# Convolution, feed-forward and routed mixture-of-experts trunk with layer norms

A Trainium2 kernel in Tile, and a series of changes to it. Each change is traced through the code, then its result is given.

The kernel takes 256 tokens of width 1024 through a convolution and feed-forward layer and then a layer of eight experts, with residuals and layer norms between them. Weights arrive by DMA in `raw` tiles; for 128-row blocks ScalarE copies a high part into `whi`, VectorE subtracts it into `wlo`, and TensorE adds three products, while smaller blocks read the raw tile directly. The expert part walks a list `plan` of gate, up and down items built from `STARTS`, and `later`, `frees` and `tick` place gathers, gate shaping, transposes and scatters between the weight halves, with at most four `mm` banks counted in `clock["banks"]`. Four further `acc` banks keep the down sums, and an expert's block that does not fit among them spills to SBUF. Tile slots, the data dependences of the code and, under `tc.manual_schedule()`, each engine's written order fix the order, and `over_capacity` handles tokens beyond `caps`.

## The inputs

The reference program's inputs, by name, type and shape:

~~~text
x: float32 [1, 256, 1024]
even_w_in: float32 [1, 1024, 1536]
even_conv_a_w: float32 [1, 31, 512]
even_conv_a_b: float32 [1, 512]
even_norm_a_g: float32 [1, 512]
even_norm_a_b: float32 [1, 512]
even_pool_w: float32 [1, 4, 128, 128]
even_pool_scale: float32 [1, 512]
even_w_out: float32 [1, 1024, 1024]
even_ln1_g: float32 [1, 1024]
even_ln1_b: float32 [1, 1024]
even_ffn_w_gate: float32 [1, 1024, 2816]
even_ffn_w_up: float32 [1, 1024, 2816]
even_ffn_w_down: float32 [1, 2816, 1024]
even_ln2_g: float32 [1, 1024]
even_ln2_b: float32 [1, 1024]
odd_w_in: float32 [1, 1024, 2560]
odd_conv_c_w: float32 [1, 3, 512]
odd_sgu_norm_g: float32 [1, 512]
odd_sgu_norm_b: float32 [1, 512]
odd_sgu_w: float32 [1, 4, 128, 128]
odd_sgu_b: float32 [1, 4, 128]
odd_w_out: float32 [1, 1024, 1024]
odd_ln1_g: float32 [1, 1024]
odd_ln1_b: float32 [1, 1024]
odd_router: float32 [1, 1024, 8]
odd_moe_w_gate: float32 [1, 8, 1024, 3584]
odd_moe_w_up: float32 [1, 8, 1024, 3584]
odd_moe_w_down: float32 [1, 8, 3584, 1024]
odd_ln2_g: float32 [1, 1024]
odd_ln2_b: float32 [1, 1024]
~~~

## The kernel

This version passes the check below. Parts that the changes do not touch are left out, as marked.

~~~python
from collections import deque
from contextlib import ExitStack
import concourse.bass as bass
import concourse.tile as tile
from concourse import mybir
from concourse._compat import with_exitstack
F32 = mybir.dt.float32
F32R = mybir.dt.float32r
I32 = mybir.dt.int32
U32 = mybir.dt.uint32
AF = mybir.ActivationFunctionType
OP = mybir.AluOpType
AX = mybir.AxisListType
PSUM = bass.MemoryType.PSUM
P = 128
T = 256
D = 1024
DB = D // P
FF = 2816
FE = 3584
NE = 8
ALPHA = 4.0 ** 0.25
EPS = 1e-5
WIN_TAPS = 31
E_TAPS = 6
LNS = ("even_ln1", "even_ln2", "odd_ln1")
RSQRT_SEED = 0x5F3759DF
HI_BUFS, LO_BUFS = 6, 5
LOOK_HI, LOOK_LO = 4, 3
RAW_BUFS = 8
WAIT = (6, 12, 6, 2)
CARRY = {(1, 0): 1, (1, 1): 2, (0, 0): 3, (0, 1): 3}
IF_AT = 7
CARRY_AT = 1
LAST_CUT = 2
AHEAD = {"ft": (0, 50), "fd": (20, 24), "fa": (2, 17), "fc": (3, 48), "fe": (7, 50), "fb": (8, 56), "f0": (9, 16), "f1": (10, 60)}
IN_HI, IN_LO = (15, 16, 17), (18, 19)
TAIL, TAIL_HI, TAIL_LO = 12, 2, 1
RANK_AT = 1
FILL = (5, 2, 5, 4)
PUMPS = (9, 9, 10, 6, 10)
PLAIN_B, PLAIN_Y = 0, 1
HOLD_EARLY, HOLD_FF = 1, 9
CUT_FF, CUT_GATE = 3, 6
FIRST_CUT = 1
WARM = (6, 0, 0)
FAST1, HI1, LO1 = True, 5, 4
ZL = (1, 3)
TURN_AT = (6, 6)
CAPS = (64, 160, 128, 128, 64, 64, 64, 64)
STARTS = ((0, 0), (2, 2), (6, 4), (1, 6), (4, 6), (5, 8), (3, 10), (7, 12))
FBLOCKS = ((0, 1024), (1024, 1024), (2048, 1024), (3072, 512))
class Halves:
    def __init__(self, tiles):
        self.tiles = tiles
    def __getitem__(self, at):
        p, k, f = at
        if isinstance(k, int):
            return self.tiles[k // 4][p, k % 4, f]
        q = k.start // 4
        return self.tiles[q][p, k.start - 4 * q:k.stop - 4 * q, f]
@with_exitstack
def tile_trunk(ctx: ExitStack, tc: tile.TileContext, a: dict, out: bass.AP, caps=CAPS, starts=STARTS,
               stop=None, dump=None):
    nc = tc.nc
    te, ve, se, pe_, sy = nc.tensor, nc.vector, nc.scalar, nc.gpsimd, nc.sync
    ctx.enter_context(tc.manual_schedule())
    consts = ctx.enter_context(tc.tile_pool(name="consts", bufs=1))
    rawp = ctx.enter_context(tc.tile_pool(name="rawp", bufs=RAW_BUFS))
    hip = ctx.enter_context(tc.tile_pool(name="hip", bufs=HI_BUFS))
    lop = ctx.enter_context(tc.tile_pool(name="lop", bufs=LO_BUFS))
    tok = ctx.enter_context(tc.tile_pool(name="tok", bufs=1))
    small = ctx.enter_context(tc.tile_pool(name="small", bufs=4))
    early = ExitStack()
    fx = ctx.enter_context(tc.tile_pool(name="fx", bufs=1, side="right"))
    big = early.enter_context(tc.tile_pool(name="big", bufs=1))
    lnp = early.enter_context(tc.tile_pool(name="lnp", bufs=1))
    psum = ctx.enter_context(tc.tile_pool(name="psum", bufs=4, space=PSUM))
    def bank(tag="mm"):
        return psum.tile([P, 512], F32, name=tag, tag=tag)
    def mm(o, lhsT, rhs, start, stop):
        te.matmul(o, lhsT, rhs, start=start, stop=stop)
# ... lines 83 to 85 left out
    def cols_chunk(w, c0):
        chunks.append((lambda: w[:, c0:c0 + 256].rearrange("(k p) f -> p k f", p=P), DB, 256))
    def rows_chunk(w, r0):
        chunks.append((lambda: w[r0:r0 + 256, :].rearrange("(k p) f -> p k f", p=P), 2, D))
    def block_chunk(w, r0, c0):
        chunks.append((lambda: w[r0:r0 + 512, c0:c0 + 512].rearrange("(k p) f -> p k f", p=P), 4, 512))
    def raw_half(n):
        c, h = divmod(n, 2)
        src, k, f = chunks[c]
        if c in ahead and ahead[c] in ("whi", "wlo"):
            if c not in raws:
                pool = hip if ahead[c] == "whi" else lop
                raws[c] = [pool.tile([P, k // 2, f], F32, name=ahead[c]) for _ in range(2)]
                for i, r in enumerate(raws[c]):
                    sy.dma_start(r, src()[:, i * k // 2:(i + 1) * k // 2, :])
            return raws[c][h]
        if c not in raws:
            tag = ahead.get(c, "raw")
            raws[c] = slot_pools[tag[:2]].tile([P, k, f], F32, name="raw", tag=tag)
            v = src()
            if c < FIRST_CUT:
                for i in range(2):
                    sy.dma_start(raws[c][:, :, i * P:(i + 1) * P], v[:, :, i * P:(i + 1) * P])
            elif c < len(chunks) - LAST_CUT:
                sy.dma_start(raws[c], v)
            else:
                for i in range(2):
                    sy.dma_start(raws[c][:, i * k // 2:(i + 1) * k // 2, :], v[:, i * k // 2:(i + 1) * k // 2, :])
        return raws[c][:, :, h * P:(h + 1) * P] if k == DB else raws[c][:, h * k // 2:(h + 1) * k // 2, :]
# ... lines 115 to 117 left out
    def prep(hi_to, lo_to):
        hi_to, lo_to = (min(v, 2 * len(chunks) - 1) for v in (hi_to, lo_to))
        while made["hi"] <= hi_to:
# ... lines 121 to 123 left out
            if n not in his and n not in plain:
                his[n] = hip.tile(list(r.shape), F32R, name="whi")
                se.activation(his[n], r, AF.Copy)
        while made["lo"] <= lo_to:
            n = made["lo"]
            made["lo"] += 1
            if n not in los and n not in plain:
                r = raw_half(n)
                los[n] = lop.tile(list(r.shape), F32R, name="wlo")
                ve.tensor_tensor(los[n], r, his[n].bitcast(F32), op=OP.subtract)
    def spare_half():
        if not spare:
            two = rawp.tile([P, 2, D], F32R, name="held", tag="raw")
            spare.extend((two[:, 0, :], two[:, 1, :]))
        return spare.pop(0)
# ... lines 139 to 156 left out
    def use_plain():
        n = state["use"]
        state["use"] = n + 1
        prep(n + LOOK_HI, n + LOOK_LO)
        return raw_half(n)
# ... lines 162 to 174 left out
    NFP = FF // 256
# ... lines 176 to 190 left out
    NFB = len(FBLOCKS)
    held_by = {"raw": [-1] * 8}
    held_by.update({tag: [-2] for tag in AHEAD})
    for c in range(max(c1 for _, c1 in AHEAD.values())):
        if c in IN_HI + IN_LO:
            continue
        tag = min((v[0], t) for t, v in held_by.items() if t == "raw" or AHEAD[t][0] <= c < AHEAD[t][1])[1]
        held_by[tag] = held_by[tag][1:] + [c]
        if tag != "raw":
            ahead[n_moe // 2 + c] = tag
    passes = [[(p, n - n0) for p, n0 in starts if 0 <= n - n0 < NFB] for n in range(max(n0 for _, n0 in starts) + NFB)]
    plan = []
    for n, g in enumerate(passes):
        gate = [("g", p, f) for p, f in g]
        up = [("u", p, f) for p, f in g]
        dn = [("d", p, f) for p, f in passes[n - 1]] if n else []
        plan += gate + (dn + up if len(g) > 1 else up + dn)
    plan += [("d", p, f) for p, f in passes[-1]]
    last = starts[-1][0]
    spills, kept = {}, []
    for p, n0 in starts:
        kept = [(m, k) for m, k in kept if m + NFB > n0]
        spills[p] = []
        for _, n in _blocks(caps[p]):
            k = 2 if n == P else 1
            spills[p].append(sum(v for _, v in kept) + k > 4)
            if not spills[p][-1]:
                kept.append((n0, k))
    if len(passes[-1]) == 1 and caps[last] < P:
        plan.insert(len(plan) - 2, plan.pop(len(plan) - 5))
    def expert(p, w, r0, nr, c0, ncol):
        def src():
            if p and p not in eid_reg:
                eid_reg[p] = sy.value_load(ctli[0:1, p:p + 1], min_val=0, max_val=NE - 1)
            if p == 0:
                v = w[0, r0:r0 + nr, c0:c0 + ncol]
            else:
                v = w[bass.ds(eid_reg[p], 1), r0:r0 + nr, c0:c0 + ncol].rearrange("o r f -> (o r) f")
            return v.rearrange("(k p) f -> p k f", p=P)
        chunks.append((src, nr // P, ncol))
    for what, p, f in plan:
        f0, nf = FBLOCKS[f]
        for h in range(nf // 256):
            if not any(n == P for _, n in _blocks(caps[p])):
                plain.update((2 * len(chunks), 2 * len(chunks) + 1))
            if what == "d":
# ... lines 237 to 243 left out
    def stay_warm(n, w, m=None):
        m = w[:, 0:512] if m is None else m
        b = bank("acc") if n else None
        for _ in range(n):
            mm(b[:, :m.shape[1]], w[:, 0:P], m, True, True)
    ev = ctx.enter_context(ExitStack())
    evp = ev.enter_context(tc.tile_pool(name="evp", bufs=1))
    lrow = evp.tile([48, P], F32, name="lrow")
    names = ("even_conv_a_b", "even_norm_a_g", "even_norm_a_b", "even_pool_scale")
    crow = evp.tile([124, P], F32, name="crow")
    vrow = evp.tile([28, P], F32, name="vrow")
    warm = consts.tile([P, 1], F32)
# ... lines 256 to 258 left out
    X = tok.tile([P, 2, D], F32, name="tok")
    for t in range(2):
        sy.dma_start(X[:, t, :], x_in[t * P:(t + 1) * P, :])
    ones = consts.tile([P, P], F32)
    ve.memset(ones, 1.0)
    ident = consts.tile([P, P], F32)
# ... lines 265 to 268 left out
    upper = consts.tile([P, P], F32)
    pe_.affine_select(upper, ones, pattern=[[1, P]], compare_op=OP.is_gt, fill=0.0, base=0,
                      channel_multiplier=-1)
    def bcast(src, n):
        return bass.AP(tensor=src.tensor, offset=src.offset, ap=[[0, P], [1, n]])
    def row_bcast(pool, src, n, name, tag=None):
        t = pool.tile([P, n], F32, name=name, tag=tag or name)
        pe_.dma_start(t, bcast(src, n))
        return t
    vecs = lnp.tile([P, 28], F32, name="vecs")
    convw = evp.tile([P, 124], F32, name="convw")
    lnv = consts.tile([P, 48], F32, name="lnv")
    def vec(n, j):
        i = 4 * names.index(n) + j
        return vecs[:, i:i + 1]
    def load_vecs():
        b = bank()
        te.transpose(b[:, 0:28], vrow, ident[:28, :28])
        te.transpose(b[:, 128:252], crow, ident[:124, :124])
        se.activation(vecs, b[:, 0:28], AF.Copy)
        se.activation(convw, b[:, 128:252], AF.Copy)
    def load_gains():
        b = bank("acc")
        te.transpose(b[:, 0:48], lrow, ident[:48, :48])
        se.activation(lnv, b[:, 0:48], AF.Copy)
    def split_T(src, dst, t):
        for q in range(2):
            b = bank()
            for k in range(4):
                te.transpose(b[:, k * P:(k + 1) * P], src[:, (4 * q + k) * P:(4 * q + k + 1) * P], ident)
            b3 = b.rearrange("p (k f) -> p k f", k=4)
            split(dst[:, 4 * q:4 * q + 4, t * P:(t + 1) * P], dst[:, 4 * q:4 * q + 4, T + t * P:T + (t + 1) * P],
                  b3)
# ... lines 302 to 357 left out
    def wm(o, lh, ll, wh, wl, start, stop):
        mm(o, lh, wh, start, False)
        mm(o, ll, wh, False, False)
        mm(o, lh, wl, False, stop)
    def split(dst_hi, dst_lo, y, scale=None):
        if scale is None:
            se.activation(dst_hi, y, AF.Copy)
            ve.tensor_tensor(dst_lo, y, dst_hi.bitcast(F32), op=OP.subtract)
        else:
            se.activation(dst_hi, y, AF.Copy, scale=scale)
            ve.scalar_tensor_tensor(dst_lo, y, scale, dst_hi.bitcast(F32), op0=OP.mult, op1=OP.subtract)
    def rstd_of(v):
        n = v.shape[1]
        def new(name):
            return small.tile([P, n], F32, name=f"{name}{n}", bufs=4 if n == 1 else 2)
        def times(y, h):
            u = new("ln_u")
            if n == 1:
                ve.tensor_scalar(u, y, y, h, op0=OP.mult, op1=OP.mult)
            else:
                ve.tensor_tensor(u, y, y, op=OP.mult)
                ve.tensor_tensor(u, u, h, op=OP.mult)
            return u
        e, y = new("ln_v"), new("ln_y")
        ve.tensor_scalar(e, v, EPS, None, op0=OP.add)
        ve.tensor_scalar(y.bitcast(I32), e.bitcast(I32), -0.5, float(RSQRT_SEED), op0=OP.mult, op1=OP.add)
        h = [new("ln_h") for _ in range(2)]
        for a_, f in zip(h, (-0.5, -1.6875)):
            ve.tensor_scalar(a_, e, f, None, op0=OP.mult)
        u, t, z, r = times(y, h[0]), new("ln_t"), new("ln_z"), new("ln_y")
        ve.scalar_tensor_tensor(t, u, 5.0 / 3.0, u, op0=OP.add, op1=OP.mult)
        ve.scalar_tensor_tensor(z, t, 1.25, y, op0=OP.add, op1=OP.mult)
        ve.scalar_tensor_tensor(r, times(z, h[1]), 2.25, z, op0=OP.add, op1=OP.mult)
        return r
    def aggregate(st):
        mv = small.tile([P, 2], F32, name="ln_mv", bufs=2)
        ve.bn_aggr(mv, st)
        return mv
    def half(h):
        return slice(h * 512, (h + 1) * 512)
    def stats(parts):
        st = small.tile([P, len(parts), 6], F32, name="ln_st")
        for i, s in enumerate(parts):
            ve.bn_stats(st[:, i, :], s)
        return aggregate(st)
    def residual(xres, acc, t, h, st):
        s = slice(h * 512, (h + 1) * 512)
        ve.scalar_tensor_tensor(xres[:, t, s], xres[:, t, s], ALPHA, acc, op0=OP.mult, op1=OP.add)
        ve.bn_stats(st[:, h, :], xres[:, t, s])
    quick = {}
    def unit(t, st, fast):
        r = X[:, t, :]
        quick.pop(t, None)
        mv = aggregate(st)
        off = small.tile([P, 1], F32, name="ln_off", bufs=2)
        if fast:
            ve.tensor_scalar(off, mv[:, 0:1], -1.0, None, op0=OP.mult)
            for h in range(2):
                s = slice(h * 512, (h + 1) * 512)
                se.activation(r[:, s], r[:, s], AF.Identity, bias=off)
            rs = rstd_of(mv[:, 1:2])
            diag = lnp.tile([P, P], F32, name="rstds", bufs=2)
            ve.tensor_scalar(diag, ident, rs, None, op0=OP.mult)
            quick[t] = diag, rs
            return
        rs = rstd_of(mv[:, 1:2])
        ve.tensor_scalar(off, mv[:, 0:1], rs, -1.0, op0=OP.mult, op1=OP.mult)
        for h in range(2):
            s = slice(h * 512, (h + 1) * 512)
            se.activation(r[:, s], r[:, s], AF.Identity, scale=rs, bias=off)
    def level(t):
        if t in quick:
            for h in range(2):
                r = X[:, t, half(h)]
                se.activation(r, r, AF.Copy, scale=quick[t][1])
    def affine(gb, t, h):
        r = X[:, t, half(h)]
        ve.tensor_tensor(r, r, gb[0][:, half(h)], op=OP.mult)
        ve.tensor_tensor(r, r, gb[1][:, half(h)], op=OP.add)
    def gains(which, rows):
        for i, w in enumerate(("_g", "_b")):
            pe_.dma_start(rows[:, i, :], bcast(a[which + w][0], D))
        return rows[:, 0, :], rows[:, 1, :]
    def residual_ln(acc, lhs, ws, which, turn, nxt, more, last=False):
        sts = [small.tile([P, 2, 6], F32, name="ln_st") for _ in range(2)]
# ... lines 443 to 445 left out
        def rows(t, upto):
            while left[t] and len(left[t]) > 2 * len(ws) - upto:
                h, i = left[t].pop(0)
                s = half(h)
                lh, ll = lhs(i, t)
                wm(acc[t][h], lh, ll, ws[i][0][:, 0, s], ws[i][1][:, 0, s], False, i == len(ws) - 1)
# ... lines 452 to 491 left out
        def lhs(i, t):
            return yT[:, ks[i], t * P:(t + 1) * P], yT[:, ks[i], T + t * P:T + (t + 1) * P]
# ... lines 494 to 513 left out
    m0 = evp.tile([P, 4, T], F32, name="m0")
    m1 = evp.tile([P, 4, P], F32, name="m1")
    ramp = evp.tile([P, 4, 16], F32, name="ramp", tag="prod", bufs=3)
# ... lines 517 to 523 left out
    xT = big.tile([P, DB, 2 * T], F32R, name="big")
# ... lines 525 to 528 left out
    gw = evp.tile([P, 4, P], F32, name="gw")
# ... lines 530 to 539 left out
    if PLAIN_B:
        x32 = rawp.tile([P, DB, T], F32, name="x32", tag="raw")
# ... lines 542 to 544 left out
    CP = WIN_TAPS - 1
    hc = evp.tile([P, 4, CP + T], F32, name="hc")
# ... lines 547 to 555 left out
    z = evp.tile([P, 4, T], F32, name="z")
    bg = deque()
    def pump(n):
        for _ in range(min(n, len(bg))):
            bg.popleft()()
    def tap(j, k):
        return hc[:, j, k:k + T], convw[:, 4 * k + j:4 * k + j + 1]
    held = [fx.tile([P, n, P], F32, name="diag", tag=tag) for n, tag in ((16, "ft"), (4 * E_TAPS - 16, "fd"))]
    def diag(j, k):
        n = E_TAPS * j + k
        return held[n // 16][:, n % 16, :]
# ... lines 567 to 574 left out
    def vtap(j, k):
        ve.scalar_tensor_tensor(z[:, j, :], *tap(j, k), z[:, j, :], op0=OP.mult, op1=OP.add)
# ... lines 577 to 586 left out
    for pair in range(2):
        for h in range(2):
            s = ws3(use())
            sig[h] = evp.tile([P, T], F32, name=f"sig{h}")
# ... lines 591 to 601 left out
    bt = evp.tile([P, 2, 512], F32, name="bt")
# ... lines 603 to 619 left out
    yT = Halves([fx.tile([P, 4, 2 * T], F32R, name=f"yT{q}", tag=f"f{q}") for q in range(2 - PLAIN_Y)])
    pooled = evp.tile([P, 4, T], F32, name="pooled")
# ... lines 622 to 633 left out
    yb = evp.tile([P, 4, T], F32, name="yb")
# ... lines 635 to 642 left out
    def conv_norm(i):
# ... lines 644 to 652 left out
        mv = small.tile([P, 2, 2], F32, name="ln_mv2", bufs=1)
        for t, b in enumerate(bs):
            st = small.tile([P, 1, 6], F32, name="ln_st1", bufs=2)
# ... lines 656 to 663 left out
    def conv_out(q):
# ... lines 665 to 669 left out
        for jj in range(2):
            j = 2 * q + jj
            s = evp.tile([P, T], F32, name="prod", bufs=3)
# ... lines 673 to 689 left out
    def dumped(which, *stacks):
        if stop == which:
            for st in stacks:
                st.close()
            for t in range(2):
                sy.dma_start(dump[t * P:(t + 1) * P, :], X[:, t, :])
        return stop == which
# ... lines 697 to 707 left out
    def ff_hidden(i, j, bg_, bu):
# ... lines 709 to 712 left out
        y = ffp.tile([P, 2 * T], F32R, name="ffh")
# ... lines 714 to 716 left out
    def ff_first(t, part):
        if t == part == 0:
            first.extend(use(4))
            firsts.extend(bank() for _ in range(4))
        for i in range(CUT_FF) if part == 0 else range(CUT_FF, 4):
            ws_tile(first[i], x1T, firsts[i], t)
    acc, lhs, ws = out_proj(yT, hook, yb if PLAIN_Y else None)
    ev.close()
    fe = ctx.enter_context(tc.tile_pool(name="fe", bufs=1, side="right"))
    evac.append(fe.tile([P, 2048], F32, name="evac", tag="fe"))
    evac.append(0)
    ffp = ffs.enter_context(tc.tile_pool(name="ffp", bufs=4))
    x1T = big.tile([P, DB, 2 * T], F32R, name="big")
    gb = gains("even_ln1", fx.tile([P, 2, D], F32, name="rows", tag="fd"))
# ... lines 731 to 750 left out
    def ff_lhs(i, t):
        y = hT[NFP - 2 + i // 2, i % 2]
        return y[:, t * P:(t + 1) * P], y[:, T + t * P:T + (t + 1) * P]
    ffs.close()
    fy = ctx.enter_context(tc.tile_pool(name="fy", bufs=1, side="right"))
    slot_pools.update(ra=rawp, f0=fx, f1=fx, fd=fx, ft=fx, fe=fe, fa=fy, fb=fy, fc=fy)
    fa = fy.tile([P, 2, 1024], F32, name="fa")
    fb = fy.tile([P, 2 * 1024 + 4], F32, name="fb")
    fc = fy.tile([P, 4, 512], F32, name="fc")
# ... lines 760 to 782 left out
    def gate_norm(t):
        mv = stats([vd[:, t, :]])
        rs = rstd_of(mv[:, 1:2])
        ve.scalar_tensor_tensor(vd[:, t, :], vd[:, t, :], mv[:, 0:1], sgg, op0=OP.subtract, op1=OP.mult)
        ve.scalar_tensor_tensor(vd[:, t, :], vd[:, t, :], rs, sgb, op0=OP.mult, op1=OP.add)
    x2T = Halves([fx.tile([P, 4, 2 * T], F32R, name=f"x2T{q}", tag=f"f{q}") for q in range(2)])
    residual_ln(acc, ff_lhs, ws, "even_ln2", turn_split(x2T, "even_ln2"), gate_rows, 4 + 3)
    evac[0] = fx.tile([P, 2048], F32, name="evac2", tag="fd")
    gb = gains("even_ln2", fe.tile([P, 2, D], F32, name="rows2", tag="fe"))
# ... lines 792 to 797 left out
    yT = big.tile([P, DB, 2 * T], F32R, name="big")
# ... lines 799 to 842 left out
    rt = lnp.tile([P, DB, NE], F32, name="rt")
    pe_.dma_start(rt, a["odd_router"][0].rearrange("(k p) e -> p k e", p=P))
    tri = [[0, 2], [1, NE]]
    iota_e2 = consts.tile([P, 2, NE], F32)
    pe_.iota(iota_e2, pattern=tri, base=0, channel_multiplier=0, allow_small_or_imprecise_dtypes=True)
    vals = consts.tile([P, 6, NE], F32)
    pe_.iota(vals[:, 4, :], pattern=[[1, NE]], base=0, channel_multiplier=0, allow_small_or_imprecise_dtypes=True)
    iota_p = consts.tile([P, NE, NE], F32)
    pe_.iota(iota_p, pattern=[[1, NE], [0, NE]], base=0, channel_multiplier=0,
             allow_small_or_imprecise_dtypes=True)
    keyofs = consts.tile([P, NE], F32)
    pe_.iota(keyofs, pattern=[[-1, NE]], base=NE - 1, channel_multiplier=0,
             allow_small_or_imprecise_dtypes=True)
    ve.memset(keyofs[:, 0:1], 65536.0)
    capt = consts.tile([P, NE], F32)
    for p in range(NE):
        ve.memset(capt[:, p:p + 1], float(caps[p]))
    slots = {}
    for base, n in {(b0, n0) for c in caps for b0, n0 in _blocks(c)}:
        t_ = consts.tile([P, P], F32, name=f"slot{base}_{n}")
        pe_.iota(t_.rearrange("p (a s) -> p a s", s=n), pattern=[[0, P // n], [1, n]], base=base + 1,
                 channel_multiplier=0, allow_small_or_imprecise_dtypes=True)
        slots[base, n] = t_
    def cst(shape, name, dt=F32):
        return consts.tile(shape, dt, name=name)
    m8, idx, idf = cst([P, 2, NE], "m8"), cst([P, 2, NE], "idx", U32), cst([P, 2, NE], "idf")
    xrT = []
    def logits_T(t, q, part):
        if part == 0:
            if not xrT:
                two = big.tile([P, 2, DB, P], F32, name="xrt", tag="big")
                xrT.extend(two[:, i] for i in range(2))
            gained_T(xrT[t][:, 4 * q:4 * q + 4, :], t, q, "odd_ln1")
# ... lines 876 to 885 left out
    gb = gains("odd_ln1", fx.tile([P, 2, D], F32, name="rows", tag="fd"))
    residual_ln(acc, lhs, ws, "odd_ln1", logits_T, logits, 4, True)
    early.close()
    if dumped("x3"):
# ... lines 890 to 919 left out
    mop = ctx.enter_context(tc.tile_pool(name="mop", bufs=2, reuse_waits="tile"))
    events = {}
    clock = {"n": 0, "free": 0, "banks": 0}
    due = deque()
    def later(d, f, *args, banks=0):
        events.setdefault(clock["n"] + d, []).append((f, args, banks))
    def take(n=1):
        clock["banks"] += n
        assert clock["banks"] <= 4
    def frees(f, *args, n=1):
        def done():
            f(*args)
            take(-n)
        events.setdefault(clock["n"] + 1, []).append((done, (), -n))
    def tick(kept=0):
# ... lines 935 to 940 left out
        while due and clock["banks"] + due[0][2] + kept * (due[0][2] > 0) <= 4:
            f, args, banks = due.popleft()
            f(*args)
    def drain():
        while events or due:
            tick()
    def step(kept=0):
        tick(kept)
        n = state["use"]
        return use(), raw_half(n)
# ... lines 951 to 955 left out
    def ranking():
        key, rank = cst([P, NE], "key"), cst([P, NE], "rank")
        ve.scalar_tensor_tensor(key, cnt, 8.0, keyofs, op0=OP.mult, op1=OP.add)
        c = mop.tile([P, 6, NE, NE], F32, name="bypos", tag="mh", bufs=2)
# ... lines 960 to 970 left out
    many = {}
    def nth(what):
        many[what] = many.get(what, -1) + 1
        return many[what]
    def part_of(pool, tag, n, shape, dt):
        i = nth(tag)
        if i == 0:
            many[tag, 0] = pool.tile([P, n] + shape, dt, name=tag + "s", tag=tag)
        return many[tag, 0][:, i % n]
    def keep(pool, tag):
        if tag not in many:
            many[tag] = pool.tile([P, 4, 512], F32R, name=tag + "k", tag=tag)
        return many[tag]
    def slot64(i):
        if i % 4 == 0:
            return own()[:, 0:512].rearrange("p (k s) -> p k s", s=64)
        if "f1" not in many:
            many["f1"] = fx.tile([P, 3, DB, 64], F32, name="f1k", tag="f1")
        return many["f1"][:, i % 4 - 1]
    def own():
        if "fe" not in many:
            many["fe"] = fe.tile([P, 2048], F32, name="fek", tag="fe")
        return many["fe"]
    def picked(wide):
        i = nth(wide)
        if not wide:
            return slot64(i - 1) if i else mop.tile([P, DB, 64], F32, name="xg0", tag="xgw", bufs=1)
        return mop.tile([P, DB, 2 * P], F32R, name="xgw", bufs=1) if i % 2 else \
            fx.tile([P, DB, 2 * P], F32R, name="xgw2", tag="f0")
    def taker(p, wide):
        i = nth(("sgT", wide))
        if p in (0, last):
            return mop.tile([P, T], F32R if wide else F32, name="sgT", bufs=1)
        if not wide:
            return own()[:, 512 + T * (i % 6):][:, 0:T]
        return keep(fy, "fa")[:, 2:4, :].rearrange("p a (k s) -> p (a k) s", s=T)[:, i % 4, :]
    def plain_picked(xg, q, b):
        se.activation(xg[:, 4 * q:4 * q + 4, 0:b.shape[2]], b, AF.Copy)
    def first_picked(xg, q, b):
        for k in range(4):
            c = 4 * q + k
            g_, b_ = (lnv[:, 16 * LNS.index("odd_ln1") + i + c:][:, :1] for i in (0, 8))
            if k < 2:
                se.activation(xg[:, c, :], b[:, k, :], AF.Identity, scale=g_, bias=b_)
            else:
                ve.tensor_scalar(xg[:, c, :], b[:, k, :], g_, b_, op0=OP.mult, op1=OP.add)
    def gather(p, bi):
        base, n = blocks[p][bi]
        it, wide = slots[base, n], n == P
        S = mop.tile([P, 2, P], F32, name="S", bufs=2)
        sv = s1P if p else s1
        for t in range(2):
            ve.tensor_scalar(S[:, t, :], it, sv[:, t, p:p + 1], None, op0=OP.is_equal)
        G = S
        if p == last:
            G = mop.tile([P, 2, P], F32, name="S", bufs=2)
            for t in range(2):
                ve.tensor_scalar(G[:, t, :], it, sv[:, t, p:p + 1], gate(p, t), op0=OP.is_equal, op1=OP.mult)
        xg = picked(wide)
        Xg[p, bi] = xg
        def pick(q):
            b = bank()
            take()
            for k in range(4):
                for t in range(2):
                    mm(b[:, k * n:(k + 1) * n], X[:, t, (4 * q + k) * P:(4 * q + k + 1) * P], S[:, t, 0:n],
                       t == 0, t == 1)
            ks = slice(4 * q, 4 * q + 4)
            b = b[:, 0:4 * n].rearrange("p (k f) -> p k f", k=4)
            if wide:
                frees(split, xg[:, ks, 0:n], xg[:, ks, n:2 * n], b)
            else:
                frees(first_picked if (p, bi) == (0, 0) else plain_picked, xg, q, b)
        def flip():
            b = bank()
            take()
            for t in range(2):
                te.transpose(b[:, t * P:(t + 1) * P], G[:, t, :], ident)
            o = Sg[p, bi] = taker(p, wide)
            frees(se.activation, o.bitcast(F32) if p == last else o, b[:, :T], AF.Copy)
        later(1, pick, 0, banks=1)
        later(2, pick, 1, banks=1)
        if (p, bi) != (0, 0):
            later(4, flip, banks=1)
        return flip
    sgate, mh = {}, {}
    def late():
        if "fd" not in many:
            many["fd"] = fx.tile([P, 2048], F32, name="fdk", tag="fd")
        return many["fd"]
    def row0(i=0, n=1):
        return late()[:, 512 * i:512 * (i + n)]
    def over_halves(p, f, mms, kept=0):
# ... lines 1064 to 1074 left out
    def project(what, p, f):
# ... lines 1076 to 1079 left out
        def sums(bi):
            if not bs:
                bs.extend([bank() for _ in range(nf // 512 if n == P else 1)] for _, n in blocks[p])
                take(n_banks)
            return bs[bi]
        def wide_mm(h, bi, w, raw):
            for j in range(kb):
                k = kb * h + j
                l = Xg[p, bi][:, k, :]
                for c, b in enumerate(sums(bi)):
                    s = slice(512 * c, 512 * c + 512)
                    wm(b, l[:, 0:P], l[:, P:2 * P], w[0][:, j, s], w[1][:, j, s], k == 0, k == DB - 1)
        def narrow_mm(h, bi, w, raw):
            for j in range(kb):
                k = kb * h + j
                for c in range(2):
                    mm(sums(bi)[0][64 * c:64 * c + 64, 0:half_f], Xg[p, bi][:, k, :],
                       raw[:, j, half_f * c:half_f * (c + 1)], k == 0, k == DB - 1)
        def slim_mm(h, bi, w, raw):
            for j in range(kb):
                k = kb * h + j
                for c in range(2):
                    at = 64 * (k % 2) + 32 * c
                    mm(sums(bi)[0][at:at + 32, 0:half_f], Xg[p, bi][:, k, 0:32],
                       raw[:, j, half_f * c:half_f * (c + 1)], k < 2, k >= DB - 2)
        over_halves(p, f, {P: wide_mm, 64: narrow_mm, 32: slim_mm}, n_banks)
        for bi, (base, n) in enumerate(blocks[p]):
            frees(shaped, p, f, what, bi, bs[bi] if n == P else [bs[bi][0][:, 0:half_f]], n=len(bs[bi]))
    def shaped(p, f, what, bi, vs):
        nf = FBLOCKS[f][1]
        wide, slim = blocks[p][bi][1] == P, blocks[p][bi][1] == 32
        if what == "g":
            if wide:
                s = row0(0, 2)[:, 0:nf]
            elif p == 0 or len(blocks[p]) > 1:
                s = mop.tile([P, 512], F32, name="sgate", bufs=1)
            else:
                s = row0(2 + nth("sgate") % 2)
            if not wide:
                s = s[0:64 if slim else P, 0:nf // 2]
            sgate[p, f, bi] = s
            if slim:
                v = vs[0]
                se.activation(s, v[64:P], AF.Copy)
                ve.tensor_tensor(s, v[0:64], s, op=OP.add)
                vs = [s]
            for i, v in enumerate(vs):
                n = v.shape[1]
                se.activation(s[:, n * i:n * (i + 1)], v, AF.Silu)
            return
        s = sgate.pop((p, f, bi))
        if slim:
            v = vs[0]
            for i in range(nf // 2 // T):
                t, c = own()[0:64, 512 + 5 * T * i:][:, 0:T], slice(T * i, T * (i + 1))
                se.activation(t, v[64:P, c], AF.Copy)
                ve.tensor_tensor(t, v[0:64, c], t, op=OP.add)
                ve.tensor_tensor(s[:, c], t, s[:, c], op=OP.mult)
        else:
            for i, v in enumerate(vs):
                c = slice(v.shape[1] * i, v.shape[1] * (i + 1))
                ve.tensor_tensor(s[:, c], v, s[:, c], op=OP.mult)
        mh.setdefault((p, f), {})[bi] = []
        for i in range(len(vs)):
            c = slice(vs[i].shape[1] * i, vs[i].shape[1] * (i + 1))
            later(1 + i, turned, p, f, bi, s[:, c], banks=1)
    def turned(p, f, bi, s):
        b = bank()
        take()
        m, n = s.shape
        for k in range(n // P):
            te.transpose(b[:, k * m:(k + 1) * m], s[:, k * P:(k + 1) * P], ident[:m, :m])
        frees(parted if blocks[p][bi][1] == P else copied, p, f, bi, b[:, 0:n // P * m])
    def parted(p, f, bi, v):
        y = mop.tile([P, 4, 2 * P], F32R, name="mh", bufs=2)
        split(y[:, :, 0:P], y[:, :, P:2 * P], v.rearrange("p (k s) -> p k s", k=4))
        mh[p, f][bi].append(y)
    def copied(p, f, bi, v):
        if p:
            y = part_of(fy, "fb", 4, [512], F32)
        else:
            y = mop.tile([P, 512], F32, name="mh0", tag="mh", bufs=2) if f < starts[1][1] else row0(2 + f % 2)
        y = y[:, 0:v.shape[1]]
        ve.tensor_copy(y, v)
        mh[p, f][bi].append(y)
    macc, ysum = {}, {}
    def down(p, f):
        nf = FBLOCKS[f][1]
        for bi, (_, n) in enumerate(blocks[p]):
            while len(mh[p, f][bi]) < (nf // 512 if n == P else 1):
                tick()
        rows = mh.pop((p, f))
        spill = spills[p]
        n_banks = sum((2 if n == P else 1) * spill[bi] for bi, (_, n) in enumerate(blocks[p]))
        new = [bi for bi in range(len(spill)) if f == 0 or spill[bi]]
        def sums(bi):
            if new:
                for i in new:
                    n = blocks[p][i][1]
                    macc[p, i] = [bank("mm" if spill[i] else "acc")[:, 0:256 if n == 32 else 512]
                                  for _ in range(2 if n == P else 1)]
# ... lines 1181 to 1183 left out
        def ends_of(bi, j):
            return (f == 0 or spill[bi]) and j == 0, (f == NFB - 1 or spill[bi]) and j == nf // P - 1
        def wide_mm(j, bi, w, raw):
            l = rows[bi][j // 4][:, j % 4, :]
            for h in range(2):
                s = slice(h * 512, (h + 1) * 512)
                wm(sums(bi)[h], l[:, 0:P], l[:, P:2 * P], w[0][:, 0, s], w[1][:, 0, s], *ends_of(bi, j))
        def narrow_mm(j, bi, w, raw):
            n = blocks[p][bi][1]
            nb = nf // 256
            at = (j % nb * 2 + j // nb) * n
            for c in range(P // n):
                mm(sums(bi)[0][n * c:n * c + n, :], rows[bi][0][:, at:at + n], raw[:, 0, 8 * n * c:8 * n * (c + 1)],
                   *ends_of(bi, j))
# ... lines 1198 to 1213 left out
    def finish(p, bi):
# ... lines 1215 to 1223 left out
        for h in range(2):
            later(d + 4 * h, settle, p, bi, h)
            for t in range(2):
                later(d + 4 * h + 3 + t, scatter, p, bi, t, h, banks=1)
    def spilled(p, f, bi, banks):
        if f == 0:
            ysum[p, bi] = [part_of(fy, "fc", 4, [512], F32)[:, 0:b.shape[1]] for b in banks]
# ... lines 1231 to 1236 left out
    def settle(p, bi, h):
        y = (ysum if spills[p][bi] else macc)[p, bi][h]
        hi, lo = (keep(fy, "fa")[:, i, :] for i in range(2))
        split(hi, lo, y)
        parts[p, bi, h] = hi, lo
    def settled(p, bi):
        if spills[p][bi]:
            parts[p, bi] = ysum[p, bi][0]
            return
        b = macc[p, bi][0]
        y = parts[p, bi] = part_of(fy, "fc", 4, [512], F32)[:, 0:b.shape[1]]
        se.activation(y, b, AF.Copy)
    def gate(p, t):
        return gates[:, t, 0:1] if p == 0 else gateP[:, t, p:p + 1]
    def scatter(p, bi, t, h):
        b = bank()
        take()
        for i, y in enumerate(parts[p, bi, h]):
            mm(b, Sg[p, bi][:, t * P:(t + 1) * P], y, i == 0, i == 1)
        frees(taken, p, t, half(h), b)
    def scatter_few(p, bi, t, i):
        n = blocks[p][bi][1]
        for h in range(2):
            b, c = bank(), 64 // n * h + i
            take()
            r, b = slice(n * c, n * c + n), b[:, 0:8 * n]
            mm(b, Sg[p, bi][r, t * P:(t + 1) * P], parts[p, bi][r, :], True, True)
            frees(taken, p, t, slice(8 * n * c, 8 * n * c + 8 * n), b)
    def taken(p, t, s, b):
        r = total[0][:, t, s]
        ve.scalar_tensor_tensor(r, b, gate(p, t), r, op0=OP.mult, op1=OP.add)
    gathers = {}
    at = len(plan)
    for n, p in reversed([(plan.index(("g", p, 0)), p) for p, n0 in starts if n0]):
        at = min(at, n - 1)
        for bi in reversed(range(len(blocks[p]))):
            at -= 1
            gathers[plan[at]] = (p, bi)
    total_at = plan.index(("d", starts[0][0], NFB - 1)) - 3
    flip = gather(0, 0)
    gating()
    prep(state["use"] + FILL[0], state["use"] + FILL[1])
    drain()
    for t in range(2):
        for h in range(2):
            affine(gb, t, h)
    later(4, flip)
    prep(state["use"] + FILL[2], state["use"] + FILL[3])
    total = []
    def start_total():
        total.append(fx.tile([P, 2, D], F32, name="total", tag="ft"))
        for i in range(4):
            t, s = i // 2, slice(i % 2 * 512, (i % 2 + 1) * 512)
            later(1 + 3 * i, pe_.tensor_scalar, total[0][:, t, s], X[:, t, s], ALPHA, None, OP.mult)
    def over_capacity():
        R = total[0]
        flag = nc.values_load(ctli[0:1, NE:NE + 1], min_val=0, max_val=1)
        with tc.If(flag > 0):
            capE, over = cst([P, NE], "capE"), cst([P, 2, NE], "over")
            c = small.tile([P, NE, NE], F32, name="bypos", bufs=1)
            ve.tensor_tensor(c, oh, capt[:, :, None].to_broadcast(sq), op=OP.mult)
            ve.tensor_reduce(capE, c.rearrange("p a e -> p e a"), axis=AX.X, op=OP.add)
            for t in range(2):
                ve.tensor_tensor(over[:, t, :], s1[:, t, :], capE, op=OP.is_gt)
            ve.tensor_tensor(over, over, gates, op=OP.mult)
            xf = fx.tile([P, DB, T], F32, name="xf", tag="f0")
            for t in range(2):
                for q in range(2):
                    b = bank()
                    for k in range(4):
                        te.transpose(b[:, k * P:(k + 1) * P], X[:, t, (4 * q + k) * P:(4 * q + k + 1) * P], ident)
                    se.activation(xf[:, 4 * q:4 * q + 4, t * P:(t + 1) * P], b.rearrange("p (k f) -> p k f", k=4),
                                  AF.Copy)
            for e in range(NE):
                with tc.For_i(0, FE, P) as f0:
                    wgu = fy.tile([P, 2, DB, P], F32, name="fbgu", tag="fc")
                    for i, w in enumerate((mg, mu)):
                        sy.dma_start(wgu[:, i], w[e][:, bass.ds(f0, P)].rearrange("(k p) f -> p k f", p=P))
                    wdt = fx.tile([P, D], F32, name="fbd", tag="f1")
                    sy.dma_start(wdt, md[e][bass.ds(f0, P), :])
                    bs = [bank(), bank()]
                    for i in range(2):
                        for k in range(DB):
                            mm(bs[i][:, :T], wgu[:, i, k, :], xf[:, k, :], k == 0, k == DB - 1)
                    s = mop.tile([P, 512], F32, name="fbh", tag="sgate", bufs=1)[:, 0:T]
                    se.activation(s, bs[0][:, :T], AF.Silu)
                    ve.tensor_tensor(s, s, bs[1][:, :T], op=OP.mult)
                    for t in range(2):
                        for h in range(2):
                            sl = slice(h * 512, (h + 1) * 512)
                            b = bank()
                            mm(b, s[:, t * P:(t + 1) * P], wdt[:, sl], True, True)
                            ve.scalar_tensor_tensor(R[:, t, sl], b, over[:, t, e:e + 1], R[:, t, sl], op0=OP.mult,
                                                    op1=OP.add)
    F = {}
    def carry(t, h):
        F[t, h] = bank("acc" if t else "mm")
        take(0 if t else 1)
        mm(F[t, h], ident, total[0][:, t, half(h)], True, False)
    end = len(plan) - len(passes[-1])
    for n, item in enumerate(plan):
        if n == RANK_AT:
            later(4, ranking)
        if n == total_at:
            start_total()
        if item in gathers:
            later(1, gather, *gathers[item])
        if n == end - IF_AT:
            drain()
            for c in range(made["hi"] // 2, state["use"] // 2 + RAW_BUFS):
                raw_half(2 * c)
            over_capacity()
        if n == end - CARRY_AT:
            for (t, h), d in CARRY.items():
                if d < 4:
                    later(d, carry, t, h, banks=0 if t else 1)
        if n >= end:
            drain()
        if n == len(plan) - 1:
            for (t, h), d in CARRY.items():
                if d >= 4:
                    later(d - 3, carry, t, h, banks=0 if t else 1)
        if item[0] == "d":
            down(*item[1:])
        else:
            project(*item)
    drain()
    lnf = mop.tile([P, 2, D], F32, name="lnf", tag="xgw", bufs=1)
    for i, n in enumerate(("odd_ln2_g", "odd_ln2_b")):
        pe_.dma_start(lnf[:, i, :], bcast(a[n][0], D))
    for bi in range(len(blocks[last])):
        if spills[last][bi]:
            spilled(last, NFB - 1, bi, macc[last, bi])
# ... lines 1370 to 1389 left out
    mv = small.tile([P, 2, 2], F32, name="ln_mv2", bufs=1)
    less = small.tile([P, 2], F32, name="ln_less", bufs=1)
    y = total[0]
    for t in range(2):
        st = small.tile([P, 2, 6], F32, name="ln_st")
# ... lines 1395 to 1404 left out
    for t in range(2):
        for h in range(2):
# ... lines 1407 to 1409 left out
            sy.dma_start(out[0][t * P:(t + 1) * P, half(h)], r)
def _blocks(c):
    return [(i, P) for i in range(0, c - P + 1, P)] + ([(c - c % P, c % P)] if c % P else [])
_INS = ["x", "even_w_in", "even_conv_a_w", "even_conv_a_b", "even_norm_a_g", "even_norm_a_b", "even_pool_w",
# ... lines 1414 to 1417 left out
def kernel(**inputs):
# ... lines 1419 to 1423 left out
    for name in _INS:
        v = _np.ascontiguousarray(inputs[name])
        arrays[f"in_{name}"] = v
        args[name] = nc.dram_tensor(f"in_{name}", v.shape, mybir.dt.from_np(v.dtype), kind="ExternalInput").ap()
    o = nc.dram_tensor("out_0", (1, T, D), F32, kind="ExternalOutput").ap()
# ... lines 1429 to 1433 left out
~~~

## The check

Each version is built for the chip and then run in the instruction-level simulator with its race detector on. The run must end, and the outputs must be finite and agree with the reference within bounds. A version can fail by a data race (a PSUM bank conflict among them), a semaphore race, a deadlock, NaN or inf, wrong values, a read of memory that it has not written, or a refusal by the build. The simulator fills memory that was never written with NaN and refuses most reads of bytes that still belong to an earlier tile. Tile gives a tile its slot at its first write; tiles of one tag take their slots in the order in which the code first writes them, while other ready work may be reordered; a deadlock over slots is found when the kernel is built.

## Change 1, to the kernel above

~~~diff
--- before.py
+++ after.py
@@ -48,7 +48,7 @@
 ZL = (1, 3)
 TURN_AT = (6, 6)
 CAPS = (64, 160, 128, 128, 64, 64, 64, 64)
-STARTS = ((0, 0), (2, 2), (6, 4), (1, 6), (4, 6), (5, 8), (3, 10), (7, 12))
+STARTS = ((0, 0), (2, 2), (1, 6), (6, 4), (4, 6), (5, 8), (3, 10), (7, 12))
 FBLOCKS = ((0, 1024), (1024, 1024), (2048, 1024), (3072, 512))
 class Halves:
     def __init__(self, tiles):
~~~

The change swaps the entries for experts 6 and 1 in `STARTS`, so the tuple is no longer ordered by starting pass, and the forward loops over it visit expert 1 before expert 6. Two things are to be checked: whether each tile that `gather` fills through `picked` gets its slot without waiting on a read issued later, and whether `spills` keeps the live `acc` banks within four.

The new tuple makes `passes[6]` start with expert 1, so `("g", 1, 0)` is item 28 of `plan` and `("g", 6, 0)` item 17. The reversed loop visits expert 6 before expert 1 and leaves `at` at 15. For expert 1 `min(at, n - 1)` keeps 15, and its two blocks land on items 14 and 13. Expert 0 last reads `Xg[0, 0]` in `("u", 0, 3)`, which is item 14.

Block (1, 0) is the second wide gather, so `picked` takes tag `xgw`, `bufs=1`, whose slot holds `xg0`. Its `split` comes three ticks into item 13, `("d", 2, 0)`, and `se.activation(dst_hi, y, AF.Copy)` waits there. Under `tc.manual_schedule()` ScalarE issues its instructions in the order in which the code writes them. With `LOOK_HI` 4, the `his[n]` copies for the last two of that item's eight halves stand behind it. Its `wide_mm` needs them, `("u", 0, 3)` follows on TensorE, and only that frees `xg0`. The circle is closed.

In `spills`, expert 6 sums to 3 + 1 and expert 4 to 5, so expert 4 spills and `acc` stays within four.

Verdict: it deadlocks.

Result: the version deadlocked.

~~~text
DeadlockException: Deadlock detected!
Tile xgw_4369 (needed by I-4403, InstActivation from kernel.py::364) is waiting for a slot of tag 'xgw' (without tag= or offset=, a tile's tag is its name) of pool 'mop' (bufs=1); all of that tag's slots are held by xg0_3677.
Tile raw_4664 (needed by I-4665, InstDMACopy from kernel.py::110) is waiting for a slot of tag 'raw' (without tag= or offset=, a tile's tag is its name) of pool 'rawp' (bufs=8); all of that tag's slots are held by raw_4441, raw_4458, raw_4476, raw_4512, raw_4541, raw_4589, raw_4616, raw_4640.
If the tiles on a line above must be live at the same time, raise bufs= for their tag or give some of them another tag.
  line 1429, in kernel: with tile.TileContext(nc) as tc:
~~~

## Change 2, to the kernel above

~~~diff
--- before.py
+++ after.py
@@ -1155,10 +1155,7 @@
         split(y[:, :, 0:P], y[:, :, P:2 * P], v.rearrange("p (k s) -> p k s", k=4))
         mh[p, f][bi].append(y)
     def copied(p, f, bi, v):
-        if p:
-            y = part_of(fy, "fb", 4, [512], F32)
-        else:
-            y = mop.tile([P, 512], F32, name="mh0", tag="mh", bufs=2) if f < starts[1][1] else row0(2 + f % 2)
+        y = part_of(fy, "fb", 4, [512], F32) if p else mop.tile([P, 512], F32, name="mh0", tag="mh", bufs=2)
         y = y[:, 0:v.shape[1]]
         ve.tensor_copy(y, v)
         mh[p, f][bi].append(y)
~~~

The change makes `copied` put every block of expert 0 in a `mop` tile of tag `mh`, where blocks from `starts[1][1]` on went to `row0(2 + f % 2)`. Two things are to be checked: whether the two `mh` slots serve `copied` and `parted` without a wait on a later `down`, and whether `late()` still first writes `fd` after the raw tiles of that tag.

Tag `mh` has `bufs=2`. The copy of expert 0's block 1 is last read by `("d", 0, 1)`, item 7 of `plan`. Block 2 is copied after `("u", 0, 2)`, item 8, and now holds one `mh` slot until `("d", 0, 2)`, item 12. Item 9, `("u", 2, 0)`, covers 1024 columns in two banks, so `shaped` queues two `turned` calls, and each ends in a `parted` with its own `mh` tile. That makes three live tiles for two slots.

The first `parted` takes the free slot. The second comes four ticks after item 9, within the four halves of item 10, and its `se.activation(dst_hi, y, AF.Copy)` waits for block 2's tile. ScalarE works in order, so the `his[n]` copies for item 11, `("g", 2, 1)`, beyond its third half stand behind that wait. TensorE cannot finish item 11, never reaches item 12, and the slot is never released.

`late()` is still first written by the gate `row0(0, 2)` of `("g", 2, 0)`, item 6. The chunks that `AHEAD` lets into `fd`, 20 to 23, belong to item 5, so that place holds.

Verdict: it deadlocks.

Result: the version deadlocked.

~~~text
DeadlockException: Deadlock detected!
Tile mh_4238 (needed by I-4239, InstActivation from kernel.py::364) is waiting for a slot of tag 'mh' (without tag= or offset=, a tile's tag is its name) of pool 'mop' (bufs=2); all of that tag's slots are held by mh0_4142, mh_4220.
Tile total_4478 (needed by I-4480, InstTensorScalarPtr from kernel.py::943) is waiting for a slot of tag 'ft' of pool 'fx' (bufs=1); all of that tag's slots are held by raw_4313.
Tile raw_4413 (needed by I-4414, InstDMACopy from kernel.py::110) is waiting for a slot of tag 'raw' (without tag= or offset=, a tile's tag is its name) of pool 'rawp' (bufs=8); all of that tag's slots are held by raw_4228, raw_4251, raw_4275, raw_4297, raw_4329, raw_4335, raw_4341, raw_4353.
[cut]
~~~

## Change 3, to the kernel above

~~~diff
--- before.py
+++ after.py
@@ -47,8 +47,8 @@
 FAST1, HI1, LO1 = True, 5, 4
 ZL = (1, 3)
 TURN_AT = (6, 6)
-CAPS = (64, 160, 128, 128, 64, 64, 64, 64)
-STARTS = ((0, 0), (2, 2), (6, 4), (1, 6), (4, 6), (5, 8), (3, 10), (7, 12))
+CAPS = (64, 160, 128, 128, 64, 64, 64, 32)
+STARTS = ((0, 0), (2, 2), (4, 4), (1, 6), (7, 6), (5, 8), (3, 10), (6, 12))
 FBLOCKS = ((0, 1024), (1024, 1024), (2048, 1024), (3072, 512))
 class Halves:
     def __init__(self, tiles):
@@ -858,11 +858,11 @@
     for p in range(NE):
         ve.memset(capt[:, p:p + 1], float(caps[p]))
     slots = {}
-    for base, n in {(b0, n0) for c in caps for b0, n0 in _blocks(c)}:
-        t_ = consts.tile([P, P], F32, name=f"slot{base}_{n}")
-        pe_.iota(t_.rearrange("p (a s) -> p a s", s=n), pattern=[[0, P // n], [1, n]], base=base + 1,
+    for n in sorted({n0 for c in caps for _, n0 in _blocks(c)}):
+        t_ = consts.tile([P, P], F32, name=f"slot{n}")
+        pe_.iota(t_.rearrange("p (a s) -> p a s", s=n), pattern=[[0, P // n], [1, n]], base=1,
                  channel_multiplier=0, allow_small_or_imprecise_dtypes=True)
-        slots[base, n] = t_
+        slots[n] = t_
     def cst(shape, name, dt=F32):
         return consts.tile(shape, dt, name=name)
     m8, idx, idf = cst([P, 2, NE], "m8"), cst([P, 2, NE], "idx", U32), cst([P, 2, NE], "idf")
@@ -1016,11 +1016,14 @@
                 ve.tensor_scalar(xg[:, c, :], b[:, k, :], g_, b_, op0=OP.mult, op1=OP.add)
     def gather(p, bi):
         base, n = blocks[p][bi]
-        it, wide = slots[base, n], n == P
+        it, wide = slots[n], n == P
         S = mop.tile([P, 2, P], F32, name="S", bufs=2)
         sv = s1P if p else s1
         for t in range(2):
-            ve.tensor_scalar(S[:, t, :], it, sv[:, t, p:p + 1], None, op0=OP.is_equal)
+            if base:
+                ve.tensor_scalar(S[:, t, :], it, sv[:, t, p:p + 1], -float(base), op0=OP.subtract, op1=OP.is_equal)
+            else:
+                ve.tensor_scalar(S[:, t, :], it, sv[:, t, p:p + 1], None, op0=OP.is_equal)
         G = S
         if p == last:
             G = mop.tile([P, 2, P], F32, name="S", bufs=2)
~~~

The change cuts expert 7's capacity to 32, reassigns the starts of experts 4, 6 and 7, and keeps one `slots` table per block size, with the base applied in `gather`. Two things are to be checked: whether the subtract and `is_equal` pair marks the same tokens as a table built with that base, and whether a lone 32-row block passes correctly through `shaped`, `down` and `scatter_few`.

`slots[n]` now holds 1 to `n`, repeated over 128 columns. Only `_blocks(160)` gives a nonzero base, the block `(128, 32)`. There column j computes `(1 + j) - s` and compares it with -128, which is true exactly for `s` = 129 + j, the value of a table built with that base. These are small integers, exact in fp32. Rank 0 gives 1 + j and never matches. Block sizes 32, 64 and 128 need three tables, as many as the old set had.

Expert 7 has the single block `(0, 32)`. Its gate goes to `row0`, cut to 64 rows, and `slim_mm` puts each parity and half of the columns in its own 32-partition quadrant, so its four start flags clear separate regions (the Trainium skill, "PSUM — Partial Sum Buffer"). `shaped` adds rows 64 to 127 to rows 0 to 63. In `down`, `at` selects 32 columns of the transposed rows for each `j`, and four column groups of 256 fill the bank's quadrants. `scatter_few` reads group `2 * h + i` against the matching repeat of `Sg`. Ranks above 32 go to `over_capacity`, since `capt` carries the new capacity. Experts 4, 6 and 7 each have one block below 128 rows before and after, so the reassigned starts leave the items in `gathers` and the counts in `spills` as they were.

Verdict: it passes the check.

Result: the version passed the check.

## Change 4, on top of change 3

~~~diff
--- before.py
+++ after.py
@@ -1020,10 +1020,7 @@
         S = mop.tile([P, 2, P], F32, name="S", bufs=2)
         sv = s1P if p else s1
         for t in range(2):
-            if base:
-                ve.tensor_scalar(S[:, t, :], it, sv[:, t, p:p + 1], -float(base), op0=OP.subtract, op1=OP.is_equal)
-            else:
-                ve.tensor_scalar(S[:, t, :], it, sv[:, t, p:p + 1], None, op0=OP.is_equal)
+            ve.tensor_scalar(S[:, t, :], it, sv[:, t, p:p + 1], None, op0=OP.is_equal)
         G = S
         if p == last:
             G = mop.tile([P, 2, P], F32, name="S", bufs=2)
~~~

The change removes the branch on `base` in `gather`, so every block compares `slots[n]` with `sv` directly. Two things are to be checked: whether `S` for a block with nonzero `base` marks the tokens whose ranks begin at `base + 1`, and whether each token within an expert's capacity is taken by exactly one of its blocks in `Xg` and `Sg`.

`slots[32]` is filled with `base=1`, so its columns hold 1 to 32, four times over. `_blocks(160)` gives expert 1 the blocks `(0, 128)` and `(128, 32)`, and in the version it starts from the second one compared `it - s` with -128 and so matched ranks 129 to 160. Now `gather(1, 1)` compares `it` with `sv[:, t, 1:2]` directly, and its `S` marks ranks 1 to 32.

`gather(1, 0)` uses `slots[128]` and marks ranks 1 to 128, so ranks 1 to 32 stand in both `Xg[1, 0]` and `Xg[1, 1]`, and the flipped `S` puts them in both `Sg` tiles. Each block's result ends in `taken`, which does `r = b * gate + r` on `total[0]`. Those tokens therefore receive expert 1's output twice.

Ranks 129 to 160 are taken by neither block. `over_capacity` does not pick them up, because `over` asks for `s1` above `capE`, which is still 160 there. The numbers stay finite, no slot or order is disturbed, and the sums for these tokens are wrong.

Verdict: it gives wrong values.

Result: the version gave wrong values.

~~~text
output 0 (1, 256, 1024): relative error 1.277e-01 (under 2e-2 is asked for); farthest at (0, 253, 264): -34.489036560058594 for 59.682518005371094
~~~

## Change 5, to the kernel above

~~~diff
--- before.py
+++ after.py
@@ -32,6 +32,7 @@
 CARRY = {(1, 0): 1, (1, 1): 2, (0, 0): 3, (0, 1): 3}
 IF_AT = 7
 CARRY_AT = 1
+TURNED_AT = 3
 LAST_CUT = 2
 AHEAD = {"ft": (0, 50), "fd": (20, 24), "fa": (2, 17), "fc": (3, 48), "fe": (7, 50), "fb": (8, 56), "f0": (9, 16), "f1": (10, 60)}
 IN_HI, IN_LO = (15, 16, 17), (18, 19)
@@ -48,7 +49,7 @@
 ZL = (1, 3)
 TURN_AT = (6, 6)
 CAPS = (64, 160, 128, 128, 64, 64, 64, 64)
-STARTS = ((0, 0), (2, 2), (6, 4), (1, 6), (4, 6), (5, 8), (3, 10), (7, 12))
+STARTS = ((0, 0), (2, 2), (1, 6), (6, 4), (4, 6), (5, 8), (3, 10), (7, 12))
 FBLOCKS = ((0, 1024), (1024, 1024), (2048, 1024), (3072, 512))
 class Halves:
     def __init__(self, tiles):
@@ -208,7 +209,7 @@
     plan += [("d", p, f) for p, f in passes[-1]]
     last = starts[-1][0]
     spills, kept = {}, []
-    for p, n0 in starts:
+    for p, n0 in sorted(starts, key=lambda s: s[1]):
         kept = [(m, k) for m, k in kept if m + NFB > n0]
         spills[p] = []
         for _, n in _blocks(caps[p]):
@@ -1142,7 +1143,7 @@
         mh.setdefault((p, f), {})[bi] = []
         for i in range(len(vs)):
             c = slice(vs[i].shape[1] * i, vs[i].shape[1] * (i + 1))
-            later(1 + i, turned, p, f, bi, s[:, c], banks=1)
+            later(TURNED_AT + i, turned, p, f, bi, s[:, c], banks=1)
     def turned(p, f, bi, s):
         b = bank()
         take()
@@ -1267,7 +1268,7 @@
         ve.scalar_tensor_tensor(r, b, gate(p, t), r, op0=OP.mult, op1=OP.add)
     gathers = {}
     at = len(plan)
-    for n, p in reversed([(plan.index(("g", p, 0)), p) for p, n0 in starts if n0]):
+    for n, p in sorted([(plan.index(("g", p, 0)), p) for p, n0 in starts if n0], reverse=True):
         at = min(at, n - 1)
         for bi in reversed(range(len(blocks[p]))):
             at -= 1
~~~

The change swaps two `STARTS` entries, sorts the starts where `spills` and `gathers` are computed, and delays `turned` from one tick to `TURNED_AT`, three ticks. Two things are to be checked: whether `turned` transposes each gate slice before a later gate overwrites its buffer, and whether the sorted loops place every `gather` and every kept `acc` bank consistently with the new `plan`.

`shaped` runs one tick after its up item, so `turned` now comes at ticks 4 and 5. The closest reuse of a wide gate is `("u", 2, 1)` followed by `("g", 2, 2)`: 1024 columns are eight halves, one tick each, and the new gate is written at tick 9. Expert 0's `sgate` has the same distance from `("u", 0, 0)` to `("g", 0, 1)`. Gates of four halves, those of block 3, follow their own buffer's up only after another item of eight. `down` ticks until `mh` holds all its rows, so a later transpose only adds ticks.

In the new `plan`, `("g", 1, 0)` is item 28 and `("g", 6, 0)` item 17. Sorted downwards, `gathers` puts (4, 0) on item 28, (1, 1) on 26, (1, 0) on 25 and (6, 0) on 15, each before its first project. Expert 0 last reads `xg0` in item 14, so slot `xgw` is free for (1, 0). Sorted `spills` counts 2 + 1 banks for experts 2 and 6, then 1 + 2 + 1 for 6 and 1; expert 4 would be a fifth and spills.

Verdict: it passes the check.

Result: the version passed the check.

## Change 6, on top of change 5

~~~diff
--- before.py
+++ after.py
@@ -1268,7 +1268,7 @@
         ve.scalar_tensor_tensor(r, b, gate(p, t), r, op0=OP.mult, op1=OP.add)
     gathers = {}
     at = len(plan)
-    for n, p in sorted([(plan.index(("g", p, 0)), p) for p, n0 in starts if n0], reverse=True):
+    for n, p in reversed([(plan.index(("g", p, 0)), p) for p, n0 in starts if n0]):
         at = min(at, n - 1)
         for bi in reversed(range(len(blocks[p]))):
             at -= 1
~~~

The change replaces the sorted order in the `gathers` loop with the reverse of `STARTS`, while `spills` stays sorted and `STARTS` lists expert 1 before expert 6. Two things are to be checked: whether every `gather` is placed before its expert's first `project`, and whether the tiles from `picked` get their slots at that position without waiting on reads issued later.

The loop walks `STARTS` backwards, and `at` only falls. Expert 4, gate item 30, gets item 28; expert 6, gate item 17, gets 15. Expert 1 comes after it with gate item 28, but `min(at, n - 1)` stays at 15, so (1, 1) goes to item 14 and (1, 0) to item 13. Expert 2 gets item 4. Every gather stands before its first project, so the first place holds.

Item 13 is `("d", 2, 0)` and item 14 is `("u", 0, 3)`, whose matmuls are the last to read `xg0`. That tile holds the one slot of tag `xgw`, and (1, 0), the second wide gather, takes the same tag. The gather, `pick` and `split` follow one tick apart, so `se.activation(dst_hi, y, AF.Copy)` is written at item 13's third tick and waits.

ScalarE works in order. `prep` has by then reached the sixth of the item's eight halves, and the `his[n]` copies for the other two stand behind the wait. Without them `wide_mm` cannot finish item 13, TensorE does not reach item 14, `xg0` keeps its slot, and the circle is closed. `TURNED_AT` touches none of these steps.

Verdict: it deadlocks.

Result: the version deadlocked.

~~~text
DeadlockException: Deadlock detected!
Tile xgw_4369 (needed by I-4403, InstActivation from kernel.py::365) is waiting for a slot of tag 'xgw' (without tag= or offset=, a tile's tag is its name) of pool 'mop' (bufs=1); all of that tag's slots are held by xg0_3677.
Tile raw_4664 (needed by I-4665, InstDMACopy from kernel.py::111) is waiting for a slot of tag 'raw' (without tag= or offset=, a tile's tag is its name) of pool 'rawp' (bufs=8); all of that tag's slots are held by raw_4441, raw_4458, raw_4476, raw_4512, raw_4541, raw_4585, raw_4616, raw_4640.
If the tiles on a line above must be live at the same time, raise bufs= for their tag or give some of them another tag.
  line 1430, in kernel: with tile.TileContext(nc) as tc:
~~~
